# A change to a kernel

A Trainium2 kernel in Tile. Each change is traced through the code before it is run; then its result is given, and at the end why.

## The inputs

From the reference program:

~~~python
D_MODEL = 1024
BATCH = 1
SEQ = 256
DEPTH = 2
N_HEADS = 8
KV_HEADS = 2
GROUP = N_HEADS // KV_HEADS
HEAD_DIM = 64
Q_DIM = N_HEADS * HEAD_DIM
KV_DIM = KV_HEADS * HEAD_DIM
WINDOW = 128
BLOCK = 128
NUM_BUCKETS = 32
MAX_DISTANCE = 128
CONV_DIM = 512
CONV_WIDTH = 31
N_BRANCHES = 2
GATE_DIM = N_BRANCHES * D_MODEL
IN_DIM = Q_DIM + 2 * KV_DIM + 2 * CONV_DIM + GATE_DIM
D_FF = 2816
PLE_DIM = 256
NEG_INF = -1e9
kernel_name = "hybrid_gated_swa_conformer_encoder"
_drawn_inputs = setup_inputs
def setup_inputs(seed: int = 0) -> dict:
    key = jax.random.key(seed)
    ks = jax.random.split(key, 26)
    f32 = jnp.float32
    def w(k, shape, fan_in):
        return jax.random.normal(k, shape, f32) * (fan_in ** -0.5)
    def gain(k, shape):
        return 1.0 + 0.02 * jax.random.normal(k, shape, f32)
    L, D = DEPTH, D_MODEL
    return {
        "x": jax.random.normal(ks[0], (BATCH, SEQ, D), f32),
        "p": jax.random.normal(ks[1], (DEPTH, BATCH, SEQ, PLE_DIM), f32),
        "rel_bias": 0.1 * jax.random.normal(ks[2], (NUM_BUCKETS, N_HEADS), f32),
        "norm_ffn1": gain(ks[3], (L, D)),
        "w_ffn1_in": w(ks[4], (L, D, 2 * D_FF), D),
        "w_ffn1_out": w(ks[5], (L, D_FF, D), D_FF),
        "norm_mix": gain(ks[6], (L, D)),
        "w_in": w(ks[7], (L, D, IN_DIM), D),
        "q_norm": gain(ks[8], (L, HEAD_DIM)),
        "k_norm": gain(ks[9], (L, HEAD_DIM)),
        "sink": 0.5 * jax.random.normal(ks[10], (L, N_HEADS), f32),
        "conv_w": w(ks[11], (L, CONV_WIDTH, CONV_DIM), CONV_WIDTH),
        "conv_b": 0.02 * jax.random.normal(ks[12], (L, CONV_DIM), f32),
        "conv_ln_g": gain(ks[13], (L, CONV_DIM)),
        "conv_ln_b": 0.02 * jax.random.normal(ks[14], (L, CONV_DIM), f32),
        "w_attn_out": w(ks[15], (L, Q_DIM, D), Q_DIM),
        "w_conv_out": w(ks[16], (L, CONV_DIM, D), CONV_DIM),
        "w_o": w(ks[17], (L, D, D), D),
        "norm_ffn2": gain(ks[18], (L, D)),
        "w_ffn2_in": w(ks[19], (L, D, 2 * D_FF), D),
        "w_ffn2_out": w(ks[20], (L, D_FF, D), D_FF),
        "norm_pe": gain(ks[21], (L, D)),
        "w_pe_gate": w(ks[22], (L, D, D), D),
        "w_pe_proj": w(ks[23], (L, PLE_DIM, D), PLE_DIM),
    }
def setup_inputs(seed=0):
    import zlib
    import numpy as np
    out = dict(_drawn_inputs(seed))
    spreads = {}
    factors = {'rel_bias': 8.0,
     'norm_ffn1': 5.686,
     'norm_mix': 6.101,
     'q_norm': 8.0,
     'k_norm': 8.0,
     'sink': 8.0,
     'conv_b': 14.215,
     'conv_ln_g': 18.909,
     'conv_ln_b': 24.563,
     'norm_ffn2': 6.232,
     'norm_pe': 64.0}
    for name, (base, spread) in spreads.items():
        noise = np.random.default_rng([zlib.crc32(name.encode()), seed]).standard_normal(out[name].shape)
        drawn = base * np.exp(spread * noise) if base else spread * noise
        out[name] = __import__('jax').numpy.asarray(drawn.astype(out[name].dtype))
    for name, factor in factors.items():
        out[name] = (out[name] * factor).astype(out[name].dtype)
    return out
~~~

## The kernel

This version passes the check below. Parts that the changes do not touch are left out, as marked.

~~~python
import math
from contextlib import ExitStack
import concourse.bass as bass
import concourse.tile as tile
from concourse import mybir
from concourse.masks import make_identity
from concourse._compat import with_exitstack
F32 = mybir.dt.float32
F32R = mybir.dt.float32r
AF = mybir.ActivationFunctionType
ALU = mybir.AluOpType
AX = mybir.AxisListType
P = 128
T = 256
D = 1024
KD = D // P
L = 2
FF = 2816
KF = FF // P
HD = 64
QD = 512
CD = 512
KC = CD // P
TAPS = 31
PAD = TAPS // 2
GROUP = 4
NH = 8
PLE = 256
NREL = 512
NEG = -1e9
LOOK = 6
RAW_BUFS = 4
BACKGROUND = 800
WEIGHTS_LAG = 100
ATTN = 7
W_BUFS = 7
ROW = 64
G0, G1, G2 = 24, 16, 8
PLACE = 4
class Weights:
    def __init__(self, tc, raw_pool, w_pool):
        self.tc, self.nc = tc, tc.nc
        self.raw_pool, self.w_pool = raw_pool, w_pool
        self.units, self.specs = [], []
        self.raw, self.ready, self.held, self.hooks = {}, {}, {}, []
        self.next_load = self.next_prep = self.next_get = 0
        self.rest, self.pin, self.lag = 0, None, 0
    def unit(self, k, n, sources):
        self.units.append((k, n, sources))
        return len(self.units) - 1
    def spec(self, k, n, pieces):
        self.specs.append((k, n, pieces, False))
    def raw_spec(self, unit, k, c0, n):
        self.specs.append((k, n, [(unit, 0, c0, 0, n)], True))
    def limit(self):
        held = [p[0] for s in self.specs[self.next_get : self.next_prep] if s[3] for p in s[2]]
        return min(held) + RAW_BUFS - 1 if held else len(self.units) - 1
    def load_upto(self, u):
        while self.next_load <= min(u, self.limit(), len(self.units) - 1):
            k, n, sources = self.units[self.next_load]
            t = self.raw_pool.tile([P, KD * 256], F32, name="raw", tag="raw")
            v = t[:, : k * n].rearrange("p (k n) -> p k n", n=n)
            for place, src in sources:
                self.nc.sync.dma_start(place(v), src)
            self.raw[self.next_load] = v
            self.next_load += 1
    def prep_upto(self, i):
        nc = self.nc
        while self.next_prep <= min(i, len(self.specs) - 1):
            k, n, pieces, as_is = self.specs[self.next_prep]
            for u, *_ in pieces:
                self.load_upto(u + RAW_BUFS - 2)
                if u >= self.next_load:
                    return
            if as_is:
                ((u, k0, s0, _, w),) = pieces
                self.ready[self.next_prep] = self.raw[u][:, k0 : k0 + k, s0 : s0 + w]
                self.next_prep += 1
                continue
            hi = self.w_pool.tile([P, KD * P], F32R, name="w_hi")
            lo = self.w_pool.tile([P, KD * P], F32R, name="w_lo")
            hv = hi[:, : k * n].rearrange("p (k n) -> p k n", n=n)
            lv = lo[:, : k * n].rearrange("p (k n) -> p k n", n=n)
            for u, k0, s0, d0, w in pieces:
                src = self.raw[u][:, k0 : k0 + k, s0 : s0 + w]
                parts = (
                    nc.scalar.copy(out=hv[:, :, d0 : d0 + w], in_=src),
                    nc.vector.tensor_tensor(
                        out=lv[:, :, d0 : d0 + w],
                        in0=src,
                        in1=hv[:, :, d0 : d0 + w].bitcast(F32),
                        op=ALU.subtract,
                    ),
                )
                if self.pin:
                    for ins in parts:
                        self.pin(ins)
                    self.pin = None
            self.ready[self.next_prep] = (hv, lv)
            self.next_prep += 1
    def later(self, n, fn):
        self.hooks.append((self.next_get + n - 1, fn))
    def finish(self):
        for _, fn in self.hooks:
            fn()
        self.hooks = []
    def get(self):
        i = self.next_get
        due = [fn for at, fn in self.hooks if at <= i]
        self.hooks = [h for h in self.hooks if h[0] > i]
        for fn in due:
            fn()
        p0 = self.tc.cur_priority
        self.tc.cur_priority = p0 + self.lag
        self.prep_upto(i + LOOK - self.rest)
        self.tc.cur_priority = p0
        self.next_get += 1
        return self.ready.pop(i)
@with_exitstack
def encoder_kernel(ctx: ExitStack, tc: tile.TileContext, a: dict, out: bass.AP):
    nc = tc.nc
    PS = bass.MemoryType.PSUM
    const = ctx.enter_context(tc.tile_pool(name="const", bufs=1))
    raw_pool = ctx.enter_context(tc.tile_pool(name="raw_pool", bufs=RAW_BUFS))
    w_pool = ctx.enter_context(tc.tile_pool(name="w_pool", bufs=W_BUFS))
    gap0 = ctx.enter_context(tc.tile_pool(name="gap0", bufs=1))
    xp = ctx.enter_context(tc.tile_pool(name="xp", bufs=1))
    tmp = ctx.enter_context(tc.tile_pool(name="tmp", bufs=2))
    gap1 = ctx.enter_context(tc.tile_pool(name="gap1", bufs=1))
    edge = const.tile([P, 24], F32, name="edge")
    nc.gpsimd.memset(edge, 0.0)
    for gap, n in ((gap0, G0), (gap1, G1)):
        nc.gpsimd.memset(gap.tile([P, n], F32, name="gap"), 0.0)
    dram = ctx.enter_context(tc.tile_pool(name="dram", bufs=1, space=bass.MemoryType.DRAM))
    mmp = ctx.enter_context(tc.tile_pool(name="mmp", bufs=4, space=PS))
    atp = ctx.enter_context(tc.tile_pool(name="atp", bufs=2, space=PS))
    def mm_tile(name):
        return mmp.tile([P, 512], F32, name=name, tag="mm")
    def at_tile(name):
        return atp.tile([P, 1024], F32, name=name, tag="at")
    ident = const.tile([P, P], F32, name="ident")
    make_identity(nc, ident)
    x_ld = raw_pool.tile([P, 2, D], F32, name="x_ld", tag="raw")
    xv = a["x"][0].rearrange("(t p) d -> p t d", p=P)
    for i in range(4):
        s = slice(i * 256, (i + 1) * 256)
        nc.sync.dma_start(x_ld[:, :, s], xv[:, :, s])
    col = {}
    par = const.tile([P, 96], F32, name="par")
    def load_params(tile_, rows, load):
        r0 = 0
        for name in rows:
            if name in ("q_norm", "k_norm"):
                for hf in range(2):
                    load(tile_[r0 : r0 + L, hf * HD : (hf + 1) * HD], a[name])
                r0 += L
                continue
            n = a[name].shape[1] // P
            load(tile_[r0 : r0 + L * n, :], a[name].rearrange("l (k p) -> (l k) p", p=P))
            r0 += L * n
    def place_params(tile_, rows, c0):
        r0 = 0
        for name in rows:
            n = 1 if name in ("q_norm", "k_norm") else a[name].shape[1] // P
            col[name] = (c0 + r0, n)
            r0 += L * n
        ps = at_tile("ps_par")
        nc.tensor.transpose(ps[:, :r0], tile_[:r0, :], ident[:r0, :r0])
        nc.scalar.copy(out=par[:, c0 : c0 + r0], in_=ps[:, :r0])
        return c0 + r0
    rows_first = const.tile([L * KD, P], F32, name="rows_first")
    load_params(rows_first, ("norm_ffn1",), nc.scalar.dma_start)
    ws = Weights(tc, raw_pool, w_pool)
    def whole(v):
        return v
    def cols_unit(w, k, c0, n):
        return ws.unit(k, n, [(whole, w[: k * P, c0 : c0 + n].rearrange("(k p) n -> p k n", p=P))])
    def ffn_specs(w_in, w_out, quick=False):
        for j in range(KF // 2):
            if quick and j == 0:
                for c in range(2):
                    for c0 in (0, FF):
                        u = cols_unit(w_in, KD, c0 + c * P, P)
                        ws.spec(KD, P, [(u, 0, 0, 0, P)])
                continue
            ug = cols_unit(w_in, KD, j * 256, 256)
            uu = cols_unit(w_in, KD, FF + j * 256, 256)
            for c in range(2):
                ws.spec(KD, P, [(ug, 0, c * P, 0, P)])
                ws.spec(KD, P, [(uu, 0, c * P, 0, P)])
        for f in range(KD // 2):
            us = [
                ws.unit(n, 256, [(whole, w_out[k0 * P : (k0 + n) * P, f * 256 : (f + 1) * 256].rearrange("(k p) n -> p k n", p=P))])
                for k0, n in KGROUPS
            ]
            for c in range(2):
                for u, (_, n) in zip(us, KGROUPS):
                    ws.spec(n, P, [(u, 0, c * P, 0, P)])
    KGROUPS = [(0, 8), (8, 7), (15, 7)]
    def mix_specs(l):
        w = a["w_in"][l]
        c0 = QD + 2 * P
        def conv_specs(j, n):
            uv = cols_unit(w, KD, c0 + j * P, n * P)
            ug = cols_unit(w, KD, c0 + CD + j * P, n * P)
            for c in range(n):
                ws.spec(KD, P, [(uv, 0, c * P, 0, P)])
                ws.spec(KD, P, [(ug, 0, c * P, 0, P)])
        conv_specs(0, 2)
        ukv = cols_unit(w, KD, QD, 256)
        for i in range(2):
            ws.spec(KC, 256, [(ukv, i * KC, 0, 0, 256)])
        for i in range(2):
            uq = cols_unit(w[i * KC * P : (i + 1) * KC * P], KC, 0, QD)
            for k in range(0, KC, 2):
                ws.spec(2, QD, [(uq, k, 0, 0, QD)])
        conv_specs(2, 2)
        g0 = QD + 2 * P + 2 * CD
        for j in range(8):
            u = cols_unit(w, KD, g0 + j * 256, 256)
            for c in range(2):
                ws.spec(KD, P, [(u, 0, c * P, 0, P)])
        w = a["w_attn_out"][l]
        for j in range(2):
            src = w[:, j * 512 : (j + 1) * 512].rearrange("(v c p) n -> v p c n", v=2, p=HD)
            u = ws.unit(KC, 512, [
                (lambda v: v[0:HD], src[0]),
                (lambda v: v[HD : 2 * HD], src[1]),
            ])
            for c in range(2):
                ws.raw_spec(u, KC, c * 256, 256)
        w = a["w_conv_out"][l]
        for j in range(2):
            u = cols_unit(w, KC, j * 512, 512)
            for c in range(2):
                ws.raw_spec(u, KC, c * 256, 256)
        w = a["w_o"][l]
        for j in range(4):
            u = cols_unit(w, KD, j * 256, 256)
            for c in range(2):
                ws.spec(KD, P, [(u, 0, c * P, 0, P)])
    def pe_specs(l):
        up = cols_unit(a["w_pe_proj"][l], 2, 0, 1024)
        for c in range(2):
            ws.spec(2, 512, [(up, 0, c * 512, 0, 512)])
        for j in range(4):
            u = cols_unit(a["w_pe_gate"][l], KD, j * 256, 256)
            for c in range(2):
                ws.spec(KD, P, [(u, 0, c * P, 0, P)])
    for l in range(L):
        ffn_specs(a["w_ffn1_in"][l], a["w_ffn1_out"][l], quick=l == 0)
        mix_specs(l)
        ffn_specs(a["w_ffn2_in"][l], a["w_ffn2_out"][l])
        pe_specs(l)
    ones_d = const.tile([P, P], F32, name="ones_d")
    nc.gpsimd.memset(ones_d, 1.0 / D)
    eps6 = const.tile([P, 1], F32, name="eps6")
    nc.gpsimd.memset(eps6, 1e-6)
    eps5 = const.tile([P, 1], F32, name="eps5")
    nc.gpsimd.memset(eps5, 1e-5)
    def pcol(name, l, k):
        c0, n = col[name]
        return par[:, c0 + l * n + k : c0 + l * n + k + 1]
    def mm3(ps, w, x, first=True, last=True, k0=0, x_k0=0, n_k=None, cols=slice(0, P)):
        (wh, wl), (xh, xl) = w, x
        n_k = wh.shape[1] if n_k is None else n_k
        for k in range(n_k):
            kx = x_k0 + k
            f, e = first and k == 0, last and k == n_k - 1
            nc.tensor.matmul(ps, wh[:, k0 + k, cols], xh[:, kx, :], start=f, stop=False)
            nc.tensor.matmul(ps, wh[:, k0 + k, cols], xl[:, kx, :], start=False, stop=False)
            nc.tensor.matmul(ps, wl[:, k0 + k, cols], xh[:, kx, :], start=False, stop=e)
    def pair(name, x, fresh):
        if not fresh:
            ps = mm_tile(name).rearrange("p (c t) -> p c t", c=2)
            return ps, [lambda c=c: mm3(ps[:, c, :], ws.get(), x) for c in range(2)]
        ps = at_tile(name).rearrange("p (c t) -> p c t", c=2)[:, :, :T]
        w = []
        def start(c):
            w.append(ws.get())
            mm3(ps[:, c, :], w[c], x, last=False, n_k=KD - 1)
        def end():
            start(1)
            for c in range(2):
                mm3(ps[:, c, :], w[c], x, first=False, k0=KD - 1, x_k0=KD - 1, n_k=1)
        return ps, [lambda: start(0), end]
    x32 = xp.tile([P, KD, T], F32, name="x32", tag="x32")
    def rows(pool, k, name, **kw):
        t = pool.tile([P, k * T + ROW], F32R, name=name, **kw)
        return t[:, PLACE : PLACE + k * T].rearrange("p (k t) -> p k t", t=T)
    def new_x(tag, name):
        return tuple(rows(xp, KD, name + part, tag=tag + part) for part in "hl")
    pending = []
    def flush():
        while pending and gate.ready:
            pending.pop(0)()
    def flush_urgent():
        with tc.high_priority(offset=300):
            flush()
    def group(products, evac):
        for i, fn in enumerate(products):
            fn()
            if i == 0:
                flush()
        pending.append(evac)
    def rsqrt_of(ps, eps, name, **kw):
        sd = tmp.tile([P, T], F32, name="sd", bufs=1)
        nc.scalar.activation(out=sd, in_=ps, func=AF.Sqrt, bias=eps)
        r = tmp.tile([P, T], F32, name=name, **kw)
        nc.vector.reciprocal(out=r, in_=sd)
        return r
    def newton(r, v, n):
        t = tmp.tile([P, n], F32, name="nwt", tag=f"nwt{n}")
        nc.gpsimd.tensor_tensor(out=t, in0=r, in1=r, op=ALU.mult)
        nc.gpsimd.tensor_tensor(out=t, in0=t, in1=v, op=ALU.mult)
        nc.gpsimd.tensor_scalar(out=t, in0=t, scalar1=-0.5, scalar2=1.5, op0=ALU.mult, op1=ALU.add)
        nc.gpsimd.tensor_tensor(out=r, in0=r, in1=t, op=ALU.mult)
    def table(func):
        tc.keep_in_program_order(nc.scalar.preload_act_table(func))
    class gate:
        ready = True
    class Stat:
        def __init__(self):
            self.acc = None
        def add(self, src):
            if self.acc is None:
                self.acc = tmp.tile([P, T], F32, name="sq_acc", bufs=1)
                nc.scalar.activation(out=self.acc, in_=src, func=AF.Square)
                return
            sq = tmp.tile([P, T], F32, name="sq")
            nc.scalar.activation(out=sq, in_=src, func=AF.Square)
            nc.gpsimd.tensor_tensor(out=self.acc, in0=self.acc, in1=sq, op=ALU.add)
        def finish(self, after, tokens=False):
            gate.ready = False
            ws.later(after, lambda: self.done(tokens))
            return self
        def done(self, tokens):
            ps = mm_tile("ps_stat")
            nc.tensor.matmul(ps[:, :T], ones_d, self.acc, start=True, stop=True)
            if tokens:
                for t in range(2):
                    nc.tensor.matmul(
                        ps[:, T + 2 * t : T + 2 * t + 2], self.acc[:, t * P : (t + 1) * P], ones_d[:, 0:2],
                        start=True, stop=True,
                    )
            gate.ready = True
            self.r = rsqrt_of(ps[:, :T], eps6, "r_x", bufs=1)
            if tokens:
                m = ps[:, T : T + 4]
                sd = tmp.tile([P, 4], F32, name="sd_tok")
                nc.scalar.activation(out=sd, in_=m, func=AF.Sqrt, bias=eps6)
                self.r_tok = tmp.tile([P, 4], F32, name="r_tok")
                nc.vector.reciprocal(out=self.r_tok, in_=sd)
                self.eps_tok = tmp.tile([P, 4], F32, name="eps_tok")
                nc.vector.tensor_scalar(
                    out=self.eps_tok, in0=m, scalar1=1e-6, scalar2=1e-6, op0=ALU.add, op1=ALU.mult
                )
    def emit_x(k, gain, xn, stat):
        src = x32[:, k, :]
        nc.scalar.activation(out=xn[0][:, k, :], in_=src, func=AF.Copy, scale=gain)
        nc.vector.scalar_tensor_tensor(
            out=xn[1][:, k, :], in0=src, scalar=gain, in1=xn[0][:, k, :].bitcast(F32),
            op0=ALU.mult, op1=ALU.subtract,
        )
        stat.add(src)
    def bcast(r, n):
        return r.unsqueeze(1).broadcast_to([P, n, T])
    def split(dst, src, c=None):
        hi, lo = dst
        nc.scalar.copy(out=hi, in_=src)
        nc.vector.tensor_tensor(out=lo, in0=src, in1=hi.bitcast(F32), op=ALU.subtract)
    x_cur = new_x("xa", "x0")
    stat = Stat()
    with tc.manual_schedule(engines={mybir.EngineType.Activation, mybir.EngineType.DVE}):
        n_par = place_params(rows_first, ("norm_ffn1",), 0)
        xT = {}
        def keep_x(k):
            copy = nc.scalar.copy if k % 2 else nc.vector.tensor_copy
            copy(out=x32[:, k, :], in_=xT[k])
        for k in range(KD):
            xT[k] = (mm_tile if 2 <= k < 6 else at_tile)("ps_xt")[:, :T]
            for t in range(2):
                nc.tensor.transpose(xT[k][:, t * P : (t + 1) * P], x_ld[:, t, k * P : (k + 1) * P], ident)
            gain = pcol("norm_ffn1", 0, k)
            xh, xl = (x[:, k, :] for x in x_cur)
            nc.scalar.activation(out=xh, in_=xT[k], func=AF.Copy, scale=gain)
            nc.vector.scalar_tensor_tensor(
                out=xl, in0=xT[k], scalar=gain, in1=xh.bitcast(F32), op0=ALU.mult, op1=ALU.subtract
            )
            if k >= 2:
                keep_x(k - 2)
        ws.prep_upto(0)
        keep_x(KD - 2)
        keep_x(KD - 1)
        ws.prep_upto(1)
        for k in range(KD):
            stat.add(x32[:, k, :])
    r_cur = stat.finish(5)
    late = {}
    rows_late = ("norm_mix", "norm_ffn2", "norm_pe", "conv_b", "conv_ln_g", "conv_ln_b", "q_norm", "k_norm")
    def late_loads(hp):
        def load(dst, src):
            tc.keep_in_program_order(nc.sync.dma_start(dst, src))
        row_ld = hp.tile([80, P], F32, name="rows_late")
        load_params(row_ld, rows_late, load)
        cw_ld = hp.tile([TAPS * KC, L, P], F32, name="cw_ld")
        for l in range(L):
            load(cw_ld[:, l, :], a["conv_w"][l].rearrange("t (c p) -> (t c) p", p=P))
        onehot = hp.tile([33, NREL], F32, name="onehot")
        load(onehot, a["onehot"])
        rb = const.tile([33, NH], F32, name="rb")
        nc.gpsimd.memset(rb[32:33, :], NEG)
        load(rb[0:32, :], a["rel_bias"])
        sink = const.tile([P, L * NH], F32, name="sink")
        load(sink, a["sink"].rearrange("l h -> (l h)").partition_broadcast(P))
        late["sink"] = sink
        late["ld"] = row_ld, cw_ld, onehot, rb
    def late_params():
        place_params(late["ld"][0], rows_late, n_par)
    def late_tables(hp):
        _, cw_ld, onehot, rb = late.pop("ld")
        cw = const.tile([P, L, TAPS, KC], F32, name="cw")
        for l in range(L):
            ps = at_tile("ps_cw")
            nc.tensor.transpose(ps[:, : TAPS * KC], cw_ld[:, l, :], ident[: TAPS * KC, : TAPS * KC])
            nc.scalar.copy(out=cw[:, l].rearrange("p t c -> p (t c)"), in_=ps[:, : TAPS * KC])
        late["cw"] = cw
        kg = const.tile([P, L], F32, name="kg")
        cq, ck = col["q_norm"][0], col["k_norm"][0]
        nc.vector.scalar_tensor_tensor(
            out=kg, in0=par[:, cq : cq + L], scalar=HD ** -0.5, in1=par[:, ck : ck + L], op0=ALU.mult, op1=ALU.mult
        )
        late["kg"] = kg
        ps = at_tile("ps_rb")
        nc.tensor.matmul(ps[:NH, :NREL], rb, onehot, start=True, stop=True)
        tb = hp.tile([NH, NREL], F32, name="tb")
        nc.vector.tensor_copy(tb, ps[:NH, :NREL])
        late["tb"] = tb
    def late_write():
        tb_d = dram.tile([NH, NREL], F32, name="tb_d")
        tc.keep_in_program_order(nc.sync.dma_start(tb_d, late.pop("tb")))
        late["tb_d"] = tb_d
    def late_bias():
        bias = const.tile([P, NH, 3 * P], F32, name="bias")
        base = late.pop("tb_d")[:, :]
        skew = bass.AP(base.tensor, base.offset, [[1, P], [NREL, NH], [1, 3 * P]])
        tc.keep_in_program_order(nc.sync.dma_start(bias, skew))
        late["bias"] = bias
    def ffn(hp, l, x_in, stat_in, gain_name, xn, stat, hooks):
        h = tuple(rows(hp, KF, "h_" + part) for part in ("hi", "lo"))
        def gate_up(j):
            ps, products = pair("ps_gu", x_in, j == 0)
            def evac():
                gu = tmp.tile([P, 2, T], F32, name="gu")
                nc.vector.tensor_tensor(
                    out=gu, in0=ps, in1=bcast(stat_in.r, 2), op=ALU.mult
                )
                sg = tmp.tile([P, T], F32, name="sg")
                nc.scalar.activation(out=sg, in_=gu[:, 0, :], func=AF.Silu)
                hh = tmp.tile([P, T], F32, name="hh")
                nc.vector.tensor_tensor(out=hh, in0=sg, in1=gu[:, 1, :], op=ALU.mult)
                split((h[0][:, j, :], h[1][:, j, :]), hh)
            group(products, evac)
        def down(f):
            ps = mm_tile("ps_fo")
            def evac():
                nc.vector.scalar_tensor_tensor(
                    out=x32[:, f, :], in0=ps[:, :T], scalar=0.5, in1=x32[:, f, :], op0=ALU.mult, op1=ALU.add
                )
                emit_x(f, pcol(gain_name, l, f), xn, stat)
            group(
                [
                    lambda i=i, k0=k0: mm3(ps[:, :T], ws.get(), h, first=i == 0, last=i == 2, x_k0=k0)
                    for i, (k0, n) in enumerate(KGROUPS)
                ],
                evac,
            )
        for j in range(KF):
            if j in hooks:
                hooks[j]()
            gate_up(j)
        for f in range(KD):
            down(f)
        flush_urgent()
    def mix(l, u, st, xn, stat):
        cw, kg, bias, sink = (late[n] for n in ("cw", "kg", "bias", "sink"))
        with tc.tile_pool(name="mix_pool", bufs=1) as mp:
            nc.gpsimd.memset(mp.tile([P, G2], F32, name="gap"), 0.0)
            cpad = mp.tile([P, KC, T + 2 * PAD], F32, name="cpad", tag="cpad")
            nc.gpsimd.memset(cpad[:, :, 0:PAD], 0.0)
            nc.gpsimd.memset(cpad[:, :, PAD + T :], 0.0)
            y = mp.tile([P, KC, T], F32, name="y")
            background = tc.cur_priority + BACKGROUND
            ws.lag = WEIGHTS_LAG
            def tap(i, t):
                src = cpad[:, i, t : t + T]
                w = cw[:, l, t, i : i + 1]
                if t == 0:
                    nc.vector.tensor_scalar(
                        out=y[:, i, :], in0=src, scalar1=w, scalar2=pcol("conv_b", l, i), op0=ALU.mult, op1=ALU.add
                    )
                else:
                    nc.vector.scalar_tensor_tensor(
                        out=y[:, i, :], in0=src, scalar=w, in1=y[:, i, :], op0=ALU.mult, op1=ALU.add
                    )
            def conv_in(i):
                ps, products = pair("ps_c", u, i == 0)
                def evac():
                    cc = tmp.tile([P, 2, T], F32, name="gu")
                    nc.vector.tensor_tensor(
                        out=cc, in0=ps, in1=bcast(st.r, 2), op=ALU.mult
                    )
                    sg = tmp.tile([P, T], F32, name="sg")
                    nc.scalar.activation(out=sg, in_=cc[:, 1, :], func=AF.Sigmoid)
                    nc.vector.tensor_tensor(out=cpad[:, i, PAD : PAD + T], in0=sg, in1=cc[:, 0, :], op=ALU.mult)
                    p0 = tc.cur_priority
                    for t in range(TAPS):
                        tc.cur_priority = background + KC * t + i
                        tap(i, t)
                    tc.cur_priority = p0
                group(products, evac)
            for i in range(2):
                conv_in(i)
            vt = mp.tile([P, 2, P], F32, name="vt")
            kn = mp.tile([P, 2, P], F32, name="kn")
            kT = mp.tile([P, T], F32, name="kT")
            def head_norms(ps, heads):
                n = 2 * heads
                ms = tmp.tile([P, n], F32, name="ms", tag=f"ms{n}", bufs=1)
                r = tmp.tile([P, n], F32, name="rh", tag=f"rh{n}", bufs=1)
                for t in range(2):
                    for h in range(heads):
                        junk = tmp.tile([P, HD], F32, name="junk")
# ... lines 534 to 537 left out
                for t in range(2):
                    s = slice(t * heads, (t + 1) * heads)
                    nc.gpsimd.tensor_scalar(
                        out=ms[:, s], in0=ms[:, s], scalar1=st.eps_tok[:, 2 * t : 2 * t + 1], scalar2=None, op0=ALU.add
                    )
                nc.scalar.activation(out=r, in_=ms, func=AF.Sqrt)
# ... lines 544 to 546 left out
            def keys_values():
                ps = at_tile("ps_kv").rearrange("p (t n) -> p t n", t=2)
                def half(i):
                    wh, wl = ws.get()
                    for t in range(2):
                        ts = slice(t * P, (t + 1) * P)
                        for k in range(KC):
                            kx = i * KC + k
                            o_ = ps[:, t, 0 : 2 * P]
                            nc.tensor.matmul(o_, u[0][:, kx, ts], wh[:, k, :], start=kx == 0, stop=False)
                            nc.tensor.matmul(o_, u[0][:, kx, ts], wl[:, k, :], start=False, stop=False)
                            nc.tensor.matmul(o_, u[1][:, kx, ts], wh[:, k, :], start=False, stop=kx == KD - 1)
                def evac():
                    for t in range(2):
                        nc.scalar.activation(
                            out=vt[:, t, :], in_=ps[:, t, P : 2 * P], func=AF.Copy,
                            scale=st.r_tok[:, 2 * t : 2 * t + 1],
                        )
                    rk = head_norms(ps, 2)
                    for t in range(2):
                        for h in range(2):
                            s = slice(h * HD, (h + 1) * HD)
                            nc.scalar.activation(
                                out=kn[:, t, s], in_=ps[:, t, s], func=AF.Copy,
                                scale=rk[:, 2 * t + h : 2 * t + h + 1],
                            )
                    ws.later(5, turn)
                def turn():
                    pt = mm_tile("ps_kt")
                    for t in range(2):
                        nc.tensor.transpose(pt[:, t * P : (t + 1) * P], kn[:, t, :], ident)
                    nc.scalar.activation(out=kT, in_=pt[:, :T], func=AF.Copy, scale=kg[:, l : l + 1])
                group([lambda i=i: half(i) for i in range(2)], evac)
            keys_values()
            qn = mp.tile([P, 2, GROUP, 2, HD], F32, name="qn", tag="sqq")
            qT = mp.tile([P, GROUP, T], F32, name="qT")
            def queries():
                ps = at_tile("ps_q").rearrange("p (t n) -> p t n", t=2)
                def part(i):
                    wh, wl = ws.get()
                    for t in range(2):
                        ts = slice(t * P, (t + 1) * P)
                        for k in range(2):
                            kx = 2 * i + k
                            o_ = ps[:, t, :]
                            nc.tensor.matmul(o_, u[0][:, kx, ts], wh[:, k, :], start=kx == 0, stop=False)
                            nc.tensor.matmul(o_, u[0][:, kx, ts], wl[:, k, :], start=False, stop=False)
                            nc.tensor.matmul(o_, u[1][:, kx, ts], wh[:, k, :], start=False, stop=kx == KD - 1)
                def evac():
                    rq = head_norms(ps, NH)
                    for t in range(2):
                        for h in range(NH):
                            nc.scalar.activation(
                                out=qn[:, t, h % GROUP, h // GROUP, :], in_=ps[:, t, h * HD : (h + 1) * HD],
                                func=AF.Copy, scale=rq[:, t * NH + h : t * NH + h + 1],
                            )
                    ws.later(4, turn)
                def turn():
                    pt = at_tile("ps_qt").rearrange("p (c t) -> p c t", c=GROUP)
                    for c in reversed(range(GROUP)):
                        for t in reversed(range(2)):
                            turned = nc.tensor.transpose(
                                pt[:, c, t * P : (t + 1) * P], qn[:, t, c].rearrange("p v d -> p (v d)"), ident
                            )
                            if (c, t) != (GROUP - 1, 1):
                                tc.keep_in_program_order(turned)
                    for c in range(0, GROUP, 2):
                        nc.scalar.copy(
                            out=qT[:, c : c + 2, :].rearrange("p c (t q) -> p (c t) q", q=P),
                            in_=pt[:, c : c + 2, :].rearrange("p c (t q) -> p (c t) q", q=P)[:, :, ::-1],
# ... lines 617 to 619 left out
            o = mp.tile([P, GROUP, T], F32, name="o")
            sc = {}
            def scores(qb):
                ps = [at_tile("ps_s").rearrange("p (c k) -> p c k", c=GROUP) for _ in range(2)]
                for c in range(GROUP):
                    for v in range(2):
                        mm = nc.tensor.matmul(
                            ps[v][:, c, :],
                            qT[v * HD : (v + 1) * HD, c, qb * P : (qb + 1) * P],
                            kT[v * HD : (v + 1) * HD, :],
                            start=True, stop=True,
                        )
                        if (c, v) != (0, 0):
                            tc.keep_in_program_order(mm)
                for v in range(2):
                    softmax(qb, v, ps[v])
            def softmax(qb, v, ps):
                s = mp.tile([P, GROUP, T], F32, name="s", tag="s", bufs=2)
                off = P - qb * P
                nm = tmp.tile([P, GROUP], F32, name="nm")
                for c in range(GROUP):
# ... lines 641 to 645 left out
                    )
                nc.gpsimd.tensor_scalar(out=nm, in0=nm, scalar1=-1.0, scalar2=None, op0=ALU.mult)
                den = tmp.tile([P, GROUP], F32, name="den")
                for c in range(GROUP):
# ... lines 650 to 652 left out
                    )
                hs = slice(l * NH + v * GROUP, l * NH + (v + 1) * GROUP)
                es = tmp.tile([P, GROUP], F32, name="es")
                nc.gpsimd.tensor_tensor(out=es, in0=nm, in1=sink[:, hs], op=ALU.add)
                nc.scalar.activation(out=es, in_=es, func=AF.Exp)
                nc.gpsimd.tensor_tensor(out=den, in0=den, in1=es, op=ALU.add)
                nc.vector.reciprocal(out=den, in_=den)
                for c in range(GROUP):
                    nc.scalar.activation(out=s[:, c, :], in_=s[:, c, :], func=AF.Copy, scale=den[:, c : c + 1])
                sc[qb, v] = s
            def attend(qb, v):
                s = sc.pop((qb, v))
                ps = at_tile("ps_pt").rearrange("p (b c q) -> p b c q", b=2, c=GROUP)
                for c in reversed(range(GROUP)):
                    for b in range(2):
                        turned = nc.tensor.transpose(ps[:, b, c, :], s[:, c, b * P : (b + 1) * P], ident)
                        if (c, b) != (GROUP - 1, 0):
                            tc.keep_in_program_order(turned)
                pT = mp.tile([P, 2, GROUP * P], F32, name="pTs", tag="pTs", bufs=2)
                nc.scalar.copy(out=pT, in_=ps.rearrange("p b c q -> p b (c q)"))
                sc[qb, v] = pT
            def gather(qb):
                pT = [sc.pop((qb, v)) for v in range(2)]
                ps = mm_tile("ps_o")
                for b in range(2):
                    for v in (1, 0):
                        mm = nc.tensor.matmul(
                            ps[v * HD : (v + 1) * HD, :],
                            vt[:, b, v * HD : (v + 1) * HD], pT[v][:, b, :],
                            start=b == 0, stop=b == 1,
                        )
                        if (b, v) != (0, 1):
                            tc.keep_in_program_order(mm)
                ov = ps.rearrange("p (c q) -> p c q", c=GROUP)
                nc.scalar.copy(out=o[:, :, qb * P : (qb + 1) * P], in_=ov[:, :, ::-1])
            for at, fn in (
                (0, lambda: scores(0)), (3, lambda: attend(0, 0)), (4, lambda: attend(0, 1)),
                (6, lambda: scores(1)), (7, lambda: gather(0)), (9, lambda: attend(1, 0)),
                (10, lambda: attend(1, 1)), (12, lambda: gather(1)),
            ):
                ws.later(at + ATTN, fn)
            for i in range(2, KC):
                conv_in(i)
            g = mp.tile([P, 2 * KD, T], F32, name="g")
            def gates(i):
                ps, products = pair("ps_g", u, False)
                def evac():
                    nc.vector.tensor_tensor(out=g[:, i : i + 2, :], in0=ps, in1=bcast(st.r, 2), op=ALU.mult)
                group(products, evac)
            def squash(i):
                gs = g[:, i : i + 4, :]
                tc.keep_in_program_order(nc.scalar.activation(out=gs, in_=gs, func=AF.Sigmoid))
            for i in range(0, 2 * KD, 2):
                gates(i)
                if i == 12:
                    for k in (0, 4, 8):
                        squash(k)
            def products(ps, x):
                w = ws.get()
                for c in range(2):
                    for k in range(KC):
                        nc.tensor.matmul(
                            ps[:, c * T : (c + 1) * T], w[:, k, c * P : (c + 1) * P], x[:, k, :],
                            start=k == 0, stop=k == KC - 1,
                        )
            def attn_out(f):
                ps = mm_tile("ps_ao")
                def evac():
                    gs = g[:, f : f + 2, :]
                    nc.vector.tensor_tensor(out=gs, in0=ps.rearrange("p (c t) -> p c t", c=2), in1=gs, op=ALU.mult)
                group([lambda: products(ps, o)], evac)
            yn = mp.tile([P, 2, CD], F32, name="yn", tag="sqq")
            def ln_by_token():
                mv = tmp.tile([P, 2, 2], F32, name="mv")
                ps = []
                for t in range(2):
                    ps.append(mm_tile("ps_yt"))
                    for i in range(KC):
                        nc.tensor.transpose(ps[t][:, i * P : (i + 1) * P], y[:, i, t * P : (t + 1) * P], ident)
                    six = tmp.tile([P, 6], F32, name="six")
                    nc.vector.bn_stats(out=six, in_=ps[t])
                    nc.vector.bn_aggr(out=mv[:, t, :], in_=six)
                rs = tmp.tile([P, 2], F32, name="rs")
# ... lines 736 to 743 left out
            def ln_by_channel():
                for i in range(0, KC, 2):
                    ps = mm_tile("ps_yc").rearrange("p (f t) -> p f t", f=2)
                    for f in range(2):
                        for t in range(2):
                            nc.tensor.transpose(
                                ps[:, f, t * P : (t + 1) * P], yn[:, t, (i + f) * P : (i + f + 1) * P], ident
                            )
# ... lines 752 to 771 left out
            def conv_out(f):
                ps = mm_tile("ps_co")
                def evac():
                    gs = g[:, KD + f : KD + f + 2, :]
                    nc.vector.tensor_tensor(out=gs, in0=ps.rearrange("p (c t) -> p c t", c=2), in1=gs, op=ALU.mult)
                    nc.vector.tensor_tensor(out=gs, in0=gs, in1=g[:, f : f + 2, :], op=ALU.add)
                    yh, yl = ym[f // KC]
                    split((yh[:, f % KC : f % KC + 2, :], yl[:, f % KC : f % KC + 2, :]), gs)
                group([lambda: products(ps, y)], evac)
            for f in range(0, KD, 2):
                conv_out(f)
            flush()
            def mix_out(f, n):
                ps = at_tile("ps_wo").rearrange("p (c t) -> p c t", c=2)[:, :, :T] if n == 2 else None
                ps = [mm_tile("ps_wo")[:, :T]] if n == 1 else [ps[:, c, :] for c in range(2)]
                def evac():
                    for c in range(n):
                        k = f + c
                        nc.vector.tensor_tensor(out=x32[:, k, :], in0=ps[c], in1=x32[:, k, :], op=ALU.add)
                        emit_x(k, pcol("norm_ffn2", l, k), xn, stat)
                def some(c, w, k0, k1):
                    for i in range(2):
                        a0, a1 = max(k0, i * KC), min(k1, (i + 1) * KC)
                        if a0 < a1:
                            mm3(ps[c], w, ym[i], first=a0 == 0, last=a1 == KD, k0=a0, x_k0=a0 - i * KC, n_k=a1 - a0)
                def all_():
                    if n == 1:
                        return some(0, ws.get(), 0, KD)
                    w = []
                    for c in range(2):
                        w.append(ws.get())
                        some(c, w[c], 0, KD - 2)
                    for c in range(2):
                        some(c, w[c], KD - 2, KD)
# ... lines 806 to 811 left out
    def embed(l, x_in, st, xn, stat):
# ... lines 813 to 815 left out
        def project(i):
            pe[i] = at_tile("ps_pp").rearrange("p (f t) -> p f t", t=T)
            for f in range(4):
                mm3(pe[i][:, f, :], pw[i], pl, cols=slice(f * P, (f + 1) * P))
        def one(f):
            ps = mm_tile("ps_pe")
            def evac():
                sg = tmp.tile([P, T], F32, name="sg")
                nc.vector.tensor_tensor(out=sg, in0=ps[:, :T], in1=st.r, op=ALU.mult)
                nc.scalar.activation(out=sg, in_=sg, func=AF.Sigmoid)
                hh = tmp.tile([P, T], F32, name="hh")
                nc.vector.tensor_tensor(out=hh, in0=pe[f // 4][:, f % 4, :], in1=sg, op=ALU.mult)
                nc.vector.tensor_tensor(out=x32[:, f, :], in0=hh, in1=x32[:, f, :], op=ALU.add)
                if xn is not None:
                    emit_x(f, pcol("norm_ffn1", l + 1, f), xn, stat)
                elif f < KD - 1:
                    ws.later(2, lambda: put(f))
            group([lambda: mm3(ps[:, :T], ws.get(), x_in)], evac)
        def put(f):
            po = mm_tile("ps_out")
            for t in range(2):
                nc.tensor.transpose(po[:, t * P : (t + 1) * P], x32[:, f, t * P : (t + 1) * P], ident)
            ot = tmp.tile([P, 2, P], F32, name="ot", tag="hh")
            nc.scalar.copy(out=ot, in_=po[:, :T].rearrange("p (t q) -> p t q", t=2))
            nc.sync.dma_start(out[0].rearrange("(t p) d -> p t d", p=P)[:, :, f * P : (f + 1) * P], ot)
# ... lines 841 to 847 left out
        ws.rest, ws.pin = 0, tc.keep_in_program_order
# ... lines 849 to 851 left out
    def embed_load(l):
        p_ld = tmp.tile([P, 2, PLE], F32, name="p_ld", tag="gu")
        tc.keep_in_program_order(nc.sync.dma_start(p_ld, a["p"][l, 0].rearrange("(t p) e -> p t e", p=P)))
        late["p_ld"] = p_ld
    def embed_input(hp):
        p_ld = late.pop("p_ld")
        pT = tuple(rows(hp, 2, "pT_" + part) for part in "hl")
        ps = mm_tile("ps_pt")
        for e in range(2):
            for t in range(2):
                nc.tensor.transpose(
                    ps[:, e * T + t * P : e * T + (t + 1) * P], p_ld[:, t, e * P : (e + 1) * P], ident
                )
        split(pT, ps.rearrange("p (e t) -> p e t", e=2))
        late["pT"] = pT
    st = r_cur
    for l in range(L):
        with tc.tile_pool(name="ffn1_pool", bufs=1) as hp:
# ... lines 870 to 872 left out
        x_cur, st = xn, stat.finish(3, tokens=True)
        xn, stat = new_x("xa", f"xf{l}"), Stat()
        mix(l, x_cur, st, xn, stat)
        x_cur, st = xn, stat.finish(3)
        with tc.tile_pool(name="ffn2_pool", bufs=1) as hp:
# ... lines 878 to 884 left out
def rel_onehot():
    import numpy as np
    rel = np.arange(NREL) - 255
    n = np.abs(rel)
    nf = np.maximum(n, 1).astype(np.float32)
    large = 8 + (np.log(nf / np.float32(8)) / np.float32(math.log(16)) * np.float32(8)).astype(np.int32)
    bucket = np.where(rel > 0, 16, 0) + np.where(n < 8, n, np.minimum(large, 15))
    m = np.zeros((33, NREL), np.float32)
    m[np.where(n <= 128, bucket, 32), np.arange(NREL)] = 1.0
    return m
_INS = [
# ... lines 896 to 899 left out
def kernel(**inputs):
# ... lines 901 to 905 left out
    for name in _INS + ["onehot"]:
        v = rel_onehot() if name == "onehot" else np.ascontiguousarray(inputs[name])
        arrays[f"in_{name}_dram"] = v
        args[name] = nc.dram_tensor(f"in_{name}_dram", v.shape, mybir.dt.from_np(v.dtype), kind="ExternalInput").ap()
    out = nc.dram_tensor("out_0_dram", (1, T, D), F32, kind="ExternalOutput").ap()
# ... lines 911 to 915 left out
~~~

## The check

Each version is built for the chip and then run in the instruction-level simulator with its race detector on. The run must end, and the outputs must be finite and agree with the reference within bounds. A version can fail by a data race, a semaphore race, a deadlock, NaN or inf, wrong values, a read of memory that it has not written, or a refusal by the build. The simulator fills memory that was never written with NaN and refuses most reads of bytes that still belong to an earlier tile. Tile gives a tile its slot at its first write; tiles of one tag take their slots in the order in which the code first writes them, while other ready work may be reordered; a deadlock over slots is found when the kernel is built.

## Change 1, to the kernel above

~~~diff
--- before.py
+++ after.py
@@ -33,6 +33,7 @@
 BACKGROUND = 800
 WEIGHTS_LAG = 100
 ATTN = 7
+WARM, BRIDGE = 7, 4
 W_BUFS = 7
 ROW = 64
 G0, G1, G2 = 24, 16, 8
@@ -44,7 +45,7 @@
         self.units, self.specs = [], []
         self.raw, self.ready, self.held, self.hooks = {}, {}, {}, []
         self.next_load = self.next_prep = self.next_get = 0
-        self.rest, self.pin, self.lag = 0, None, 0
+        self.rest, self.pin, self.lag, self.parts = 0, None, 0, 1
     def unit(self, k, n, sources):
         self.units.append((k, n, sources))
         return len(self.units) - 1
@@ -81,14 +82,16 @@
             lo = self.w_pool.tile([P, KD * P], F32R, name="w_lo")
             hv = hi[:, : k * n].rearrange("p (k n) -> p k n", n=n)
             lv = lo[:, : k * n].rearrange("p (k n) -> p k n", n=n)
-            for u, k0, s0, d0, w in pieces:
-                src = self.raw[u][:, k0 : k0 + k, s0 : s0 + w]
+            step = k // self.parts
+            for a, (u, k0, s0, d0, w) in ((a, p) for a in range(0, k, step) for p in pieces):
+                at = slice(a, a + step)
+                src = self.raw[u][:, k0 + a : k0 + a + step, s0 : s0 + w]
                 parts = (
-                    nc.scalar.copy(out=hv[:, :, d0 : d0 + w], in_=src),
+                    nc.scalar.copy(out=hv[:, at, d0 : d0 + w], in_=src),
                     nc.vector.tensor_tensor(
-                        out=lv[:, :, d0 : d0 + w],
+                        out=lv[:, at, d0 : d0 + w],
                         in0=src,
-                        in1=hv[:, :, d0 : d0 + w].bitcast(F32),
+                        in1=hv[:, at, d0 : d0 + w].bitcast(F32),
                         op=ALU.subtract,
                     ),
                 )
@@ -138,8 +141,15 @@
         return mmp.tile([P, 512], F32, name=name, tag="mm")
     def at_tile(name):
         return atp.tile([P, 1024], F32, name=name, tag="at")
+    ones_d = const.tile([P, P], F32, name="ones_d")
+    nc.gpsimd.memset(ones_d, 1.0 / D)
     ident = const.tile([P, P], F32, name="ident")
     make_identity(nc, ident)
+    def work(n):
+        warm = at_tile("ps_warm")
+        for _ in range(n):
+            tc.keep_in_program_order(nc.tensor.matmul(warm[:, :P], ones_d, ones_d, start=True, stop=True))
+    work(WARM)
     x_ld = raw_pool.tile([P, 2, D], F32, name="x_ld", tag="raw")
     xv = a["x"][0].rearrange("(t p) d -> p t d", p=P)
     for i in range(4):
@@ -252,8 +262,6 @@
         mix_specs(l)
         ffn_specs(a["w_ffn2_in"][l], a["w_ffn2_out"][l])
         pe_specs(l)
-    ones_d = const.tile([P, P], F32, name="ones_d")
-    nc.gpsimd.memset(ones_d, 1.0 / D)
     eps6 = const.tile([P, 1], F32, name="eps6")
     nc.gpsimd.memset(eps6, 1e-6)
     eps5 = const.tile([P, 1], F32, name="eps5")
@@ -270,7 +278,12 @@
             nc.tensor.matmul(ps, wh[:, k0 + k, cols], xh[:, kx, :], start=f, stop=False)
             nc.tensor.matmul(ps, wh[:, k0 + k, cols], xl[:, kx, :], start=False, stop=False)
             nc.tensor.matmul(ps, wl[:, k0 + k, cols], xh[:, kx, :], start=False, stop=e)
-    def pair(name, x, fresh):
+    def by_pass(ps, w, x, n_k):
+        (wh, wl), (xh, xl) = w, x
+        for i, (wa, xa) in enumerate(((wh, xh), (wh, xl), (wl, xh))):
+            for k in range(n_k):
+                nc.tensor.matmul(ps, wa[:, k, :], xa[:, k, :], start=i == 0 and k == 0, stop=False)
+    def pair(name, x, fresh, early=False):
         if not fresh:
             ps = mm_tile(name).rearrange("p (c t) -> p c t", c=2)
             return ps, [lambda c=c: mm3(ps[:, c, :], ws.get(), x) for c in range(2)]
@@ -278,7 +291,10 @@
         w = []
         def start(c):
             w.append(ws.get())
-            mm3(ps[:, c, :], w[c], x, last=False, n_k=KD - 1)
+            if early:
+                by_pass(ps[:, c, :], w[c], x, KD - 1)
+            else:
+                mm3(ps[:, c, :], w[c], x, last=False, n_k=KD - 1)
         def end():
             start(1)
             for c in range(2):
@@ -369,16 +385,16 @@
         hi, lo = dst
         nc.scalar.copy(out=hi, in_=src)
         nc.vector.tensor_tensor(out=lo, in0=src, in1=hi.bitcast(F32), op=ALU.subtract)
-    x_cur = new_x("xa", "x0")
+    x_first = x_cur = new_x("xa", "x0")
     stat = Stat()
     with tc.manual_schedule(engines={mybir.EngineType.Activation, mybir.EngineType.DVE}):
         n_par = place_params(rows_first, ("norm_ffn1",), 0)
         xT = {}
         def keep_x(k):
-            copy = nc.scalar.copy if k % 2 else nc.vector.tensor_copy
+            copy = nc.scalar.copy if k in (5, 7) else nc.vector.tensor_copy
             copy(out=x32[:, k, :], in_=xT[k])
         for k in range(KD):
-            xT[k] = (mm_tile if 2 <= k < 6 else at_tile)("ps_xt")[:, :T]
+            xT[k] = (mm_tile if k >= 2 else at_tile)("ps_xt")[:, :T]
             for t in range(2):
                 nc.tensor.transpose(xT[k][:, t * P : (t + 1) * P], x_ld[:, t, k * P : (k + 1) * P], ident)
             gain = pcol("norm_ffn1", 0, k)
@@ -387,12 +403,16 @@
             nc.vector.scalar_tensor_tensor(
                 out=xl, in0=xT[k], scalar=gain, in1=xh.bitcast(F32), op0=ALU.mult, op1=ALU.subtract
             )
-            if k >= 2:
-                keep_x(k - 2)
+            if k in (1, 3):
+                keep_x(k - 1)
+                keep_x(k)
+        work(BRIDGE)
+        ws.parts = 2
         ws.prep_upto(0)
-        keep_x(KD - 2)
-        keep_x(KD - 1)
+        ws.parts = 1
         ws.prep_upto(1)
+        for k in range(4, KD):
+            keep_x(k)
         for k in range(KD):
             stat.add(x32[:, k, :])
     r_cur = stat.finish(5)
@@ -449,7 +469,7 @@
     def ffn(hp, l, x_in, stat_in, gain_name, xn, stat, hooks):
         h = tuple(rows(hp, KF, "h_" + part) for part in ("hi", "lo"))
         def gate_up(j):
-            ps, products = pair("ps_gu", x_in, j == 0)
+            ps, products = pair("ps_gu", x_in, j == 0, early=x_in is x_first)
             def evac():
                 gu = tmp.tile([P, 2, T], F32, name="gu")
                 nc.vector.tensor_tensor(
~~~

### Trace

**Step 1. The hunks, in order.**
- Constants: `WARM, BRIDGE = 7, 4`.
- `Weights.__init__`: new field `parts`, initially 1.
- `prep_upto`: each hi/lo split is cut along the k axis in pieces of `step = k // self.parts` blocks. It touches the raw views, `w_hi` and `w_lo`.
- Setup: `ones_d` and its memset move ahead of `ident`. A helper `work(n)` takes an `at` PSUM tile and issues n pinned matmuls. `work(WARM)` is called.
- The old `ones_d` allocation is removed.
- `by_pass` is added, and `pair` gains `early`.
- `x_first` names the first x pair. In the opening block, `keep_x` changes engines and times, and `xT[6]` and `xT[7]` move from tag `at` to tag `mm`. `work(BRIDGE)` is added, and prep 0 runs with `parts = 2`.
- `gate_up` passes `early=x_in is x_first`.

**Step 2. Does the split of prep 0 cover all of hi and lo?** Spec 0 comes from `quick and j == 0`, which gives `ws.spec(KD, P, [(u, 0, 0, 0, P)])`, so k = 8, k0 = 0, w = 128. With `parts = 2`, step = 4 and a takes 0 and 4. Trip one reads raw blocks 0:4 and writes `hv[:, 0:4, 0:128]`. Trip two reads `k0 + a : k0 + a + step` = 4:8 and writes 4:8. Shapes agree at [128, 4, 128]. The subtract reads `hv[:, at, ...]`, which the copy of the same trip wrote. All eight blocks are filled.

With `parts = 1`, step = k, and `range(0, k, k)` yields only 0. This holds for odd k too: the 7-block groups of `KGROUPS` give 0:7. The slice then equals the old one. Could `parts = 2` reach a spec with k = 7? `ws.parts = 1` stands before `ws.prep_upto(1)`, and `prep_upto(0)` stops at index 0, so no. The generator's loop variables do not overwrite `k`, and the method has no other `a`. Pieces with several entries would be walked for each a, which is also complete.

**Step 3. Who writes `ones_d` before its first read?** `nc.gpsimd.memset(ones_d, 1.0 / D)` is traced directly before `make_identity`, and `work(WARM)` comes after both. The later read in `Stat.done` uses the same Python name, and the removed lines were only its old definition. GpSimd writes it and TensorE reads it, and Tile places the semaphore for that pair. The pool `const` holds the same set of tiles, so its space does not grow.

**Step 4. Are the warm matmuls legal?** Output `warm[:, :P]` is 128 fp32 columns, 512 bytes, inside one 2 KiB bank. Both operands are the SBUF fp32 tile [128, 128]; `self.acc` and `ones_d` are already multiplied in fp32 in `done`. Each has `start=True, stop=True`, so it overwrites. Values are 128/2^20, finite. Seven writes to the same columns all come from TensorE in one row tile; the Trainium skill's PSUM page says matmuls complete in program order, so these writes land in order. Nothing reads `warm`, so the value cannot reach an output.

**Step 5. Slots of tag `at` (2 slots, 2 banks each).** First writes in code order: `ps_warm` A, `ps_par` B, `xT[0]` A, `xT[1]` B, the bridge's `ps_warm` A, then `ps_gu` of j = 0 in B.
- `xT[0]` needs the seven matmuls done; they wait only for a memset.
- `xT[1]` needs `ps_par` copied to `par` by ScalarE, traced earlier.
- The bridge needs `xT[0]` released: its readers are the hi activation, the lo subtract and `keep_x(0)`, the last traced at k = 1.
- `ps_gu` needs `keep_x(1)`, also at k = 1.

Every release stands ahead of its taker. PSUM totals 4 × 1 + 2 × 2 = 8 banks, as before.

**Step 6. Slots of tag `mm` (4 slots): can six transposed tiles deadlock?** k = 2, 3, 4, 5 take slots 0 to 3. At k = 3 the lines `keep_x(k - 1)` and `keep_x(k)` read `xT[2]` and `xT[3]`, their last readers. k = 6 takes slot 0 and k = 7 takes slot 1. ScalarE and VectorE run in traced order here, so the question is whether the order on either puts a wait on xT[6] ahead of `keep_x(2)`. The vector order is lo(2), lo(3), keep 2, keep 3, lo(4), lo(5), lo(6). Lo(6) follows keep 2. ScalarE has hi(2), hi(3), then hi(4) onward, and neither keep 2 nor keep 3 is on it, since only 5 and 7 are. No cycle forms.

After k = 7 the four slots hold xT[4] to xT[7] until `for k in range(4, KD): keep_x(k)`. Between lie the bridge and preps 0 and 1, none of which takes an `mm` tile. The next `mm` takers are later pairs and `ps_stat`, after the block.

**Step 7. Does prep wait on something stuck behind it?** `prep_upto(0)` calls `load_upto(2)`: units 0, 1, 2 plus `x_ld` fill four raw slots. `prep_upto(1)` calls `load_upto(3)`; unit 3 takes `x_ld`'s slot once all transposes have read it. Transposes of k = 6 and 7 need keep 2 and 3, which precede prep 0 on VectorE. Prep 1 itself needs only unit 1, already issued. So the load queue is free of a loop.

**Step 8. Is every block of `x32` written before `stat.add`?** keep_x runs for 0, 1 (k = 1), 2, 3 (k = 3), and 4 to 7 after prep 1. All eight precede the loop of `stat.add`. The vector copy from PSUM fp32 to SBUF has one PSUM input, which is allowed. ScalarE and VectorE both read xT[5] and xT[7], but Tile orders two engines on a bank of one tensor, so the PSUM collision named by the skill does not arise.

**Step 9. The bridge's pins.** `tc.keep_in_program_order` holds the four matmuls behind earlier TensorE work, the last being the transposes of k = 7. Those depend on keep 3 and on the loads of x, never on the bridge. Nothing on ScalarE or VectorE reads the bridge tile. The pin cannot close a cycle.

**Step 10. Does `by_pass` keep the sum and the written bits?** `ps` is split into c = 0 and c = 1 with a stride of 512 floats, so each lies in its own bank and one `start` cannot clear the other's bits. For c = 0: i = 0, k = 0 has start True; then wh·xh for k = 1..6, wh·xl for 0..6, wl·xh for 0..6, 21 matmuls in all. `mm3(..., first=False, k0=KD - 1, x_k0=KD - 1, n_k=1)` adds the three products at k = 7 and stops. That is 24 terms, the same as before, in another order. Rounding changes only at fp32 level. Widths match: w is [., 8, 128], x is [., 8, 256]. Start(1) is issued in `end`, with the same shape.

**Step 11. `early`.** `x_first = x_cur = ...` binds one tuple, and x_cur is later rebound. The `ffn` calls are in lines left out; either truth value gives a complete sum, so the result does not rest on them.

**Step 12. Forecast.** No suspicion stayed open. The riskiest new access is the transpose of k = 6 into an `mm` slot that xT[2] held; it is closed by `if k in (1, 3)` with `keep_x(k - 1)`, traced before it. Next is the unread warm tile, closed by its release depending only on its own matmuls. The version should pass.

Verdict before the run: it passes the check (chance of passing: 90 in 100).

### Result

The version passed the check.

## Why change 1 passed

A near version deadlocked:

~~~text
DeadlockException: Deadlock detected!
Tile raw_185 (needed by I-186, InstDMACopy from kernel.py::65) is waiting for a slot of tag 'raw' (without tag= or offset=, a tile's tag is its name) of pool 'raw_pool' (bufs=4); all of that tag's slots are held by raw_173, raw_175, raw_177, x_ld_105.
Tile ps_xt_130 (needed by I-131, InstMatmult from kernel.py::399) is waiting for a slot of tag 'at' of pool 'atp' (bufs=2); all of that tag's slots are held by ps_warm_97, ps_xt_125.
Tile ps_xt_159 (needed by I-160, InstMatmult from kernel.py::399) is waiting for a slot of tag 'mm' of pool 'mmp' (bufs=4); all of that tag's slots are held by ps_xt_137, ps_xt_142, ps_xt_149, ps_xt_154.
[cut]
~~~

From that version to this one:

~~~diff
--- before.py
+++ after.py
@@ -146,6 +146,6 @@
     ident = const.tile([P, P], F32, name="ident")
     make_identity(nc, ident)
-    warm = at_tile("ps_warm")
     def work(n):
+        warm = at_tile("ps_warm")
         for _ in range(n):
             tc.keep_in_program_order(nc.tensor.matmul(warm[:, :P], ones_d, ones_d, start=True, stop=True))
~~~

The tightest place is tag `at`, with `bufs=2`. `warm = at_tile("ps_warm")` inside `work` gives `work(WARM)` and `work(BRIDGE)` a tile each. The first is finished after seven matmuls, so `ps_par`, `xT[0]` and `xT[1]` can follow in two slots. The bridge's tile takes its slot only after `keep_x(0)`.

The near version made one tile before `work`. Its last write was in `work(BRIDGE)`, after the transposes of k = 7, so it held a slot throughout. The message shows this: `ps_xt_130` waits for tag `at`, held by `ps_warm_97` and `ps_xt_125`, by position in the code `xT[1]` and `xT[0]`. The last reader of `xT[0]` is `keep_x(0)`, traced at `if k in (1, 3)` behind the subtract of k = 1, which reads `xT[1]`. Under `tc.manual_schedule` VectorE keeps that order, so neither slot can come free.

The `mm` line (four `ps_xt` tiles held) and the `raw` line (`x_ld_105` held) are likely consequences: `keep_x(2)` and `keep_x(3)` stand behind the stuck subtract, and later transposes still have to read `x_ld`. The deciding rule, a slot held until a tile's last access, comes from the message and the code. The deadlock is found at build, so nothing reached a chip.

The trace in hindsight. The forecast was right. Step 5 decided it: it listed the `at` takers as warm, `ps_par`, `xT[0]`, `xT[1]`, the bridge's own warm tile, then `ps_gu`, and gave each a release ahead of it. It did not say that `keep_x(0)` stands behind the subtract of k = 1, the order that made the near version fatal. Step 6 did that work for `mm`.

Recounts agree: 8 PSUM banks, 21 plus 3 = 24 matmuls per column half, k = 8 cut in two steps of 4.

Step 11 touched the left-out `ffn` calls but did not rest on them. Step 9 read the meaning of `keep_in_program_order` from its name. The pass settles the slot doubts of steps 5 to 7 and 9.

To carry over. When one PSUM tile serves both an early and a late burst of dummy matmuls, count its slot as taken for the whole span between them. Then check, on each engine whose order is fixed, that no release of a remaining slot stands behind an instruction needing the next tile.
